# A change to a kernel

A Trainium2 kernel in Tile for eight cores. Each change is traced through the code before it is run; then its result is given, and at the end why.

## The inputs

From the reference program:

~~~python
D_MODEL = 2048
BATCH = 1
SEQ = 256
DEPTH = 2
GRID_W = 64
CTX_LEN = 256
N_MIXERS = 2
MIXER_MLA = 0
MIXER_FOURIER = 1
N_MLA_LAYERS = (DEPTH + 1) // 2
N_FNO_LAYERS = DEPTH // 2
N_HEADS = 16
Q_LORA = 512
KV_LORA = 512
QK_NOPE = 128
QK_ROPE = 64
V_DIM = 128
ROPE_BASE = 10000.0
Q_BLOCK = 128
SM_SCALE = (QK_NOPE + QK_ROPE) ** -0.5
FNO_GROUPS = 8
FNO_GROUP_DIM = D_MODEL // FNO_GROUPS
D_FF = 5632
CONV_W = 3
NORM_EPS = 1e-6
N_MOD = 6
kernel_name = "hybrid_mla_fnet_convffn_dit"
_drawn_inputs = setup_float32
def setup_float32(seed: int = 0) -> dict:
    key = jax.random.key(0)
    ks = jax.random.split(key, 20)
    nrm = jax.random.normal
    f32 = jnp.float32
    D = D_MODEL
    return {
        "x": nrm(ks[0], (BATCH, SEQ, D), f32),
        "c": nrm(ks[1], (BATCH, D), f32),
        "ctx": nrm(ks[2], (BATCH, CTX_LEN, D), f32),
        "c_ctx": nrm(ks[3], (D,), f32),
        "ada_w": nrm(ks[4], (DEPTH, D, N_MOD * D), f32) * D ** -0.5,
        "ada_b": nrm(ks[5], (DEPTH, N_MOD * D), f32) * 0.02,
        "norm1_g": 1.0 + 0.02 * nrm(ks[6], (DEPTH, D), f32),
        "norm2_g": 1.0 + 0.02 * nrm(ks[7], (DEPTH, D), f32),
        "mla_w_dqkv": nrm(ks[8], (N_MLA_LAYERS, D, Q_LORA + KV_LORA + QK_ROPE), f32) * D ** -0.5,
        "mla_q_norm_g": 1.0 + 0.02 * nrm(ks[9], (N_MLA_LAYERS, Q_LORA), f32),
        "mla_kv_norm_g": 1.0 + 0.02 * nrm(ks[10], (N_MLA_LAYERS, KV_LORA), f32),
        "mla_w_uq": nrm(ks[11], (N_MLA_LAYERS, Q_LORA, N_HEADS * (QK_NOPE + QK_ROPE)), f32) * Q_LORA ** -0.5,
        "mla_w_ukv": nrm(ks[12], (N_MLA_LAYERS, KV_LORA, N_HEADS * (QK_NOPE + V_DIM)), f32) * KV_LORA ** -0.5,
        "mla_w_o": nrm(ks[13], (N_MLA_LAYERS, N_HEADS * V_DIM, D), f32) * (N_HEADS * V_DIM) ** -0.5,
        "fno_w": nrm(ks[14], (N_FNO_LAYERS, D, D), f32) * D ** -0.5,
        "ffn_w_up": nrm(ks[15], (DEPTH, D, 2 * D_FF), f32) * D ** -0.5,
        "ffn_conv_w": nrm(ks[16], (DEPTH, CONV_W, 2 * D_FF), f32) * CONV_W ** -0.5,
        "ffn_conv_b": nrm(ks[17], (DEPTH, 2 * D_FF), f32) * 0.02,
        "ffn_w_down": nrm(ks[18], (DEPTH, D_FF, D), f32) * D_FF ** -0.5,
        "final_norm_g": 1.0 + 0.02 * nrm(ks[19], (D,), f32),
    }
def setup_float32(seed=0):
    import zlib
    import numpy as np
    out = dict(_drawn_inputs(seed))
    spreads = {}
    factors = {'norm1_g': 6.941,
     'norm2_g': 2.841,
     'mla_q_norm_g': 8.0,
     'mla_kv_norm_g': 8.0,
     'ffn_conv_b': 3.589,
     'final_norm_g': 2.922}
    for name, (base, spread) in spreads.items():
        noise = np.random.default_rng([zlib.crc32(name.encode()), seed]).standard_normal(out[name].shape)
        drawn = base * np.exp(spread * noise) if base else spread * noise
        out[name] = __import__('jax').numpy.asarray(drawn.astype(out[name].dtype))
    for name, factor in factors.items():
        out[name] = (out[name] * factor).astype(out[name].dtype)
    return out
def setup_inputs():
    return {k: jnp.asarray(v).astype(jnp.bfloat16) for k, v in setup_float32(0).items()}
~~~

## The kernel

This version passes the check below. Parts that the changes do not touch are left out, as marked.

~~~python
import numpy as np
import ml_dtypes
import contextlib
import concourse.bass as bass
import concourse.tile as tile
from concourse import mybir
BF = mybir.dt.bfloat16
F32 = mybir.dt.float32
F16 = mybir.dt.float16
ALU = mybir.AluOpType
ACTF = mybir.ActivationFunctionType
AX = mybir.AxisListType
DEP = mybir.DependencyInfo(mybir.DependencyClass.Sync, mybir.DependencyReason.DATA)
G8 = [list(range(8))]
A8 = ("core_a", "core_b", "hbm")
D = 2048
EPS = 1e-6
DFF = 5632
FF = DFF // 8
SM = 192 ** -0.5
CAP = 1100000
def input_shard_spec():
# ... lines 23 to 35 left out
def _tables():
# ... lines 37 to 58 left out
    C, S = np.cos(th) / 16.0, np.sin(th) / 16.0
# ... lines 60 to 64 left out
class _K:
    def __init__(self, tc, ins, outs):
        self.tc, self.nc, self.ins, self.outs = tc, tc.nc, ins, outs
        self.loads = []
        self.q = []
        self.pending = None
        self.ncoll = 0
    def load(self, out, in_):
        self.q.append((out, in_))
    def mark(self, name):
        self.q.append(name)
    def gate(self, ins, name):
        self.pending = ins
        self.pump(name)
    def pump(self, name):
        while True:
            e = self.q.pop(0)
            if isinstance(e, str):
                assert e == name, (e, name)
                return
            i = self.issue(*e)
            if self.pending is not None:
                self.tc.add_manual_dep(i.ins, self.pending.ins.name, DEP, reason="gate")
                self.pending = None
    def issue(self, out, in_):
# ... lines 90 to 94 left out
        for prev, m in reversed(self.loads):
            tot += m
            if tot > CAP:
                self.tc.add_manual_dep(i.ins, prev.ins.name, DEP, reason="window")
# ... lines 99 to 101 left out
    def coll(self, outs, sems):
        self.ncoll += 1
        return self.tc.collective(replica_groups=G8, shared_outs=outs, sems=sems)
    def run(self):
# ... lines 106 to 111 left out
        with contextlib.ExitStack() as st:
            P = lambda name, bufs=1: st.enter_context(tc.sbuf_pool(name=name, bufs=bufs))
# ... lines 114 to 118 left out
            ET = mybir.EngineType
            with tc.manual_schedule(engines={ET.PE, ET.Activation, ET.DVE, ET.Pool, ET.SP}):
                self.body(early_d, trig_d, late_d)
    def mm(self, shape=(128, 512), dt=F32):
        return self.psp.tile(list(shape), dt, name="mm", tag="mm")
    def sm(self, shape, dt=F32):
        return self.psm.tile(list(shape), dt, name="smt", tag="smt", bufs=2)
    def warm(self, n):
        ps = self.sm([128, 256])
        for _ in range(int(2 * n)):
            self.nc.tensor.matmul(ps[:], self.fill[:, 0:128], self.fill[:], start=True, stop=True)
    def body(self, early_d, trig_d, late_d):
        tc, nc, ins = self.tc, self.nc, self.ins
        cp, wp, tp = self.cp, self.wp, self.tp
        V, A, T, PL = nc.vector, nc.scalar, nc.tensor, nc.gpsimd
        T_ = lambda shape, dt, name, tag=None: cp.tile(list(shape), dt, name=name, tag=tag or name)
# ... lines 135 to 142 left out
        rc_ = T_([32, 128], BF, "rows_c")
        PL.dma_start(out=rc_[0:16, :], in_=ins["c"].rearrange("o (k p) -> (o k) p", p=128))
        PL.dma_start(out=rc_[16:32, :], in_=ins["c_ctx"].rearrange("(k p) -> k p", p=128))
        A.dma_start(out=early[:], in_=early_d[:, :])
        rows = T_([28, 128], BF, "rows")
        rowsB = T_([14, 128], BF, "rowsB")
        PL.dma_start(out=rows[0:4, :], in_=ins["norm1_g"].rearrange("l (t p) -> (l t) p", p=128))
        gpid = PL.partition_id()
        adab = ins["ada_b"].rearrange("l (m f) -> (l m) f", f=2048)
        for t in range(2):
            PL.dma_start(out=rows[4 + 12 * t : 16 + 12 * t, :],
                         in_=adab[:, t * 128 : t * 128 + 1920][:, bass.ds(gpid * 256, 128)])
        self.fill = early
# ... lines 156 to 158 left out
        pls = [wp.tile([128, 8, 192 + 64 * i], F16, name=f"pl{i}", tag=f"dnw{i}", bufs=1) for i in range(2)]
        rc1 = [wp.tile([128, 8, 192 + 64 * i], F16, name=f"rc1{i}", tag="dnw2" if i else "late", bufs=1) for i in range(2)]
        G = {}
        ada = {}
        def load_ada(l, m, halves=None, brk=None):
            if halves:
                hs_ = [wp.tile([128, 8, 256], BF, name="adah", tag=t, bufs=1) for t in halves]
                sl = lambda k: (hs_[k // 8], k % 8)
            else:
                w = wp.tile([128, 16, 256], BF, name="adaw", tag="adaw", bufs=3)
                sl = lambda k: (w, k)
            src = ins["ada_w"][l, :, m * 2048 : (m + 1) * 2048][:, bass.ds(pid * 256, 256)]
            src = src.rearrange("(k p) n -> p k n", p=128)
            for q in range(4):
                t, o = sl(q * 4)
                if q in (brk or {}):
                    self.mark(brk[q])
                if (l, m, q) == (0, 4, 1):
                    self.load(t[:, o : o + 2, :], src[:, 4:6, :])
                    self.mark('c')
                    self.load(t[:, o + 2 : o + 4, :], src[:, 6:8, :])
                else:
                    self.load(t[:, o : o + 4, :], src[:, q * 4 : q * 4 + 4, :])
            ada[l, m] = lambda k, c: sl(k)[0][:, sl(k)[1], c * 128 : (c + 1) * 128]
        load_ada(0, 1)
        wdq = wp.tile([128, 2, 1152], BF, name="wdq", tag="wdq", bufs=1)
        dsrc = ins["mla_w_dqkv"].rearrange("o (t p) n -> p (o t) n", p=128)
        for t in range(2):
            self.load(wdq[:, t, 0:1088], dsrc[:, t, :])
        load_ada(0, 0)
        wuq = wp.tile([128, 4, 512], BF, name="wuq")
        usrc = ins["mla_w_uq"].rearrange("o (t p) n -> p (o t) n", p=128)
        self.load(wuq[:, :, 0:384], usrc)
        wukv = wp.tile([128, 4, 512], BF, name="wukv", tag="wukv", bufs=1)
        ksrc = ins["mla_w_ukv"].rearrange("o (t p) n -> p (o t) n", p=128)
        for q0, n in ((0, 2), (2, 1), (3, 1)):
            self.load(wukv[:, q0 : q0 + n, :], ksrc[:, q0 : q0 + n, :])
            if q0 == 2:
                self.mark('a')
                self.pump('a')
        trig_o = T_([128, 2, 32], F16, "trig_o")
        trig_c = T_([128, 2, 68], F16, "trig_c")
        nc.sync.dma_start(out=trig_c[:], in_=trig_d[:, 512:648].rearrange("p (c n) -> p c n", c=2))
        for i in range(2):
            nc.sync.dma_start(out=trig_o[:, i, :], in_=trig_d[:, i * 256 : (i + 1) * 256][:, bass.ds(pid * 32, 32)])
        def load_col(w, src):
            for q in range(4):
                self.load(w[:, q * 4 : q * 4 + 4, :], src[:, q * 4 : q * 4 + 4, :])
        load_ada(0, 2)
        wo = wp.tile([128, 16, 256], BF, name="wo", tag="wo", bufs=1)
        wsrc = ins["mla_w_o"].rearrange("o (t p) n -> p (o t) n", p=128)
        load_ada(0, 4)
        for q in range(4):
            self.load(wo[:, q * 4 : q * 4 + 4, :], wsrc[:, q * 4 : q * 4 + 4, :])
        up, dn = {}, {}
        dnt = wp.tile([128, 2048], BF, name="dnt")
        def load_up(l, g, marks={}):
            c0, n, vo = ((0, 256, 256), (256, 448, 512))[g]
            w = wp.tile([128, 16, vo + n], BF, name=f"up{g}", tag=f"up{g}", bufs=1)
            wv = w[:].rearrange("p (r t) n -> p t r n", t=2)
            m = (4, 2)[g]
            i = 0
            for t in range(2):
                for r0, h in [(r0, h) for r0 in range(0, 8, m) for h in range(2)] if g or not t else [(r0, h) for h in range(2) for r0 in (0, 4)]:
                        if i in marks:
                            self.mark(marks[i])
                        i += 1
                        src = ins["ffn_w_up"][l][:, h * DFF : (h + 1) * DFF][:, bass.ds(pid * FF + c0, n)]
                        src = src.rearrange("(r t p) n -> p t r n", t=2, p=128)[:, t, r0 : r0 + m, :]
                        if (l, g, i) == (0, 0, 8):
                            self.load(wv[:, t, r0 : r0 + 2, h * vo : h * vo + n], src[:, 0:2])
                            self.mark('e')
                            self.load(wv[:, t, r0 + 2 : r0 + 4, h * vo : h * vo + n], src[:, 2:4])
                        else:
                            self.load(wv[:, t, r0 : r0 + m, h * vo : h * vo + n], src)
            up[l, g] = w
        def load_dn(l):
            src = ins["ffn_w_down"][l]
            ws = []
            for jj in range(3):
                w = wp.tile([128, 2 if jj < 2 else 1, 2048], BF, name="dnw", tag=f"dnw{jj}", bufs=1)
                for q in range(2 if jj < 2 else 1):
                    j = jj * 2 + q
                    for c in range(2):
                        cs_ = slice(c * 1024, (c + 1) * 1024)
                        self.load(w[:, q, cs_], src[j * 128 : (j + 1) * 128, cs_])
                    ws.append(w[:, q, :])
            self.load(dnt[0:64, :], src[640:704, :])
            ws.append(dnt[:])
            dn[l] = ws
        ones = T_([128, 128], BF, "ones")
        V.memset(ones[:], 1.0)
        mhalf = T_([128, 4], F32, "mhalf")
        V.memset(mhalf[:], -0.5)
        ones32 = T_([128, 128], F32, "ones32")
        PL.memset(ones32[:], 1.0)
        sst = T_([128, 4], F32, "sst")
        xsq = T_([128, 4, 256], BF, "xsq", "pT0")
        ssp = T_([128, 8], BF, "ssp")
        ssx = T_([128, 8, 8], BF, "ssx")
        for i in (2, 3, 0, 1):
            A.activation(xsq[:, i, :], xtok[:, i // 2, i % 2, :], ACTF.Square, accum_out=sst[:, i : i + 1])
        cps = self.sm([128, 32], BF)
        T.transpose(cps[:], rc_[:, :], ident[0:32, 0:32])
        cs = T_([128, 16, 2], F16, "cs")
        A.activation(cs[:].rearrange("p k v -> p v k"), cps[:].rearrange("p (v k) -> p v k", v=2), ACTF.Silu)
        A.activation(dum[:, 1:2], dum[:, 2:3], ACTF.Sqrt)
        act = T_([128, 6, 256], BF, "act")
        V.tensor_copy(ssp[:, 0:4], sst[:])
        V.tensor_tensor(ssp[:, 4:8], sst[:], ssp[:, 0:4], ALU.subtract)
        with self.coll([ssx[:]], 1) as cc:
            inc = cc.remote_dma_broadcast_einops(ssx[:], ssp[:], remote_sem=cc.sems[0], repeat="R p f -> S p R f")
            PL.dma_start(out=rowsB[4:8, :], in_=ins["mla_q_norm_g"].rearrange("l (t p) -> (l t) p", p=128))
            PL.dma_start(out=rowsB[8:12, :], in_=ins["mla_kv_norm_g"].rearrange("l (t p) -> (l t) p", p=128))
            PL.dma_start(out=rowsB[0:4, :], in_=ins["norm2_g"].rearrange("l (t p) -> (l t) p", p=128))
            PL.dma_start(out=rowsB[12:14, :], in_=ins["final_norm_g"].rearrange("(t p) -> t p", p=128))
            sel = T_([128, 2, 32], BF, "sel")
            PL.dma_start(out=sel[:], in_=self.sel_d[:, bass.ds(gpid * 64, 64)].rearrange("p (s i) -> p s i", s=2))
            cc.wait_inc(cc.sems[0], inc, acquire=[ssx[:]])
        vec = T_([128, 28], F32, "vec")
        vecB = T_([128, 14], F32, "vecB")
        n1g = lambda l: vec[:, 2 * l : 2 + 2 * l]
        n2g = lambda l: vecB[:, 2 * l : 2 + 2 * l]
        adabv = vec[:, 4:28].rearrange("p (t l m) -> p l m t", t=2, l=2)
        gg = T_([128, 4, 3], F32, "gg")
        v_kv = lambda ap: ap.rearrange("p (g r i) -> p r g i", g=2, r=8)
        v_x = lambda ap: ap.rearrange("p (r i) -> p r i", r=8)
        mods = {}
        gps = {}
        def gemv_mm(l, m, both=False):
            w = ada[l, m]
            n = 2 if both else 1
            ps = self.sm([128, 2, 2])
            for t in range(2):
                for k in range(16):
                    T.matmul(ps[:, t, 0:n], w(k, t), cs[:, k, 0:n],
                             start=k == 0, stop=k == 15)
            gps[l, m] = ps
        def gemv_part(l, m, ks):
            w = ada[l, m]
            if ks[0] == 0:
                gps[l, m] = self.sm([128, 2, 2])
            for t in range(2):
                for k in ks:
                    T.matmul(gps[l, m][:, t, 0:1], w(k, t), cs[:, k, 0:1],
                             start=k == 0 and t == 0, stop=k == 15 and t == 1)
        def gemv_add(l, m, both=False, out=None):
            ps = gps[l, m]
            o = out if out is not None else T_([128, 2, 2], F32, f"mod{l}{m}")
            b = adabv[:, l, m, :]
            if both:
                V.tensor_tensor(o[:], ps[:], b.unsqueeze(2).broadcast_to([128, 2, 2]), ALU.add)
            else:
                V.tensor_tensor(o[:, :, 0], ps[:, :, 0], b, ALU.add)
            mods[l, m] = o
            return o
        def gemv(l, m, both=False, out=None):
            gemv_mm(l, m, both)
            return gemv_add(l, m, both, out)
        def gvec(l, m, g, name, both=False, k=float(D) ** 0.5):
            o = mods[l, m]
            r = T_([128, 2, 2], F32, name)
            gs = T_([128, 2], F32, name + "s")
            V.tensor_scalar(gs[:], g, k, None, ALU.mult)
            for t in range(2):
                n = 2 if both else 1
                V.tensor_scalar(r[:, t, 0:n], o[:, t, 0:n], 1.0, gs[:, t : t + 1], ALU.add, ALU.mult)
            return r
        xps_ = []
        for g in (1, 0):
            xp = self.mm([128, 2, 256], BF)
            for s in range(2):
                for t in range(2):
                    T.transpose(xp[:, t, s * 128 : (s + 1) * 128], xtok[:, g, s, t * 128 : (t + 1) * 128], ident)
            xps_.append(xp)
        gps[0, 1] = self.sm([128, 2, 2])
        for q in range(4):
            for t in range(2):
# ... lines 337 to 341 left out
            if q == 2:
                vps = self.mm([128, 28], BF)
                T.transpose(vps[:], rows[:, :], ident[0:28, 0:28])
                V.tensor_copy(vec[:], vps[:])
# ... lines 346 to 353 left out
        with self.coll([r[:] for r in rc1] + [bpr[:]], 3) as cc:
            def wkv(t, c0):
                return wdq[:, t, c0 : c0 + 128]
            def dq(i, k):
                ev = A.copy if i else V.tensor_copy
                pl = pls[i]
                if k == 0:
                    ps = self.mm([128, 2, 256])
                    for j2 in range(2):
                        j = 2 * i + j2
# ... lines 364 to 368 left out
                else:
                    ps = self.mm()
                    c0 = 512 + (2 * i + k - 1) * 128
                    for t in range(2):
# ... lines 373 to 379 left out
            V.tensor_scalar(r1l[:], sstot[:], 1.0 / D, EPS, ALU.mult, ALU.add)
            PL.tensor_copy(wdq[:, :, 1088:1152], wdq[:, :, 1024:1088])
            PL.tensor_tensor(r1t[:], r1l[:], mhalf[:], ALU.pow)
            incs = []
            for k in range(4):
# ... lines 385 to 399 left out
            def send1(i):
                incs.append(cc.remote_dma_broadcast_einops(rc1[i][:], pls[i][:], remote_sem=cc.sems[i],
                                                           rearrange="R p S f -> S p R f"))
# ... lines 403 to 407 left out
            for v in range(2):
                V.tensor_tensor(shr[:, :, 1 - v], gps[0, 0][:, :, v], adabv[:, 0, 0, :], ALU.add)
            V.tensor_copy(xT[:], xps_[0][:])
            psB = self.sm([128, 14])
            for j in range(4):
                for t in range(2):
                    T.matmul(psB[:, 3 * j : 3 * j + 1], wdq[:, t, j * 128 : (j + 1) * 128], shr[:, t, 1:2],
                             start=t == 0, stop=t == 1)
            for j in range(5):
                c0 = 512 + j * 128
                o = 3 * j + 1 if j < 4 else 12
                for t in range(2):
                    T.matmul(psB[:, o : o + 2], wkv(t, c0), shr[:, t, :], start=t == 0, stop=t == 1)
            self.warm(1.5)
            bp = T_([128, 14], F16, "bp")
            last = V.tensor_copy(bp[:], psB[:])
            self.gate(last, 'c')
            incb = cc.remote_dma_broadcast_einops(bpr[:], bp[:], remote_sem=cc.sems[2], repeat="R p f -> S p R f")
            send1(1)
            inc0, inc = incs
            psRB = self.mm([128, 160])
            for s in range(2):
                T.matmul(psRB[:], ones32[:], dgr[:, s, 0:5, :], start=s == 0, stop=s == 1)
            rb1 = T_([128, 5, 32], F32, "rb1", "pT0")
            V.tensor_copy(rb1[:], psRB[:].rearrange("p (c i) -> p c i", i=32))
            psE = self.sm([96, 1])
            for s in range(2):
                T.matmul(psE[:], dgr[:, s, 5:8, :], ones32[:, 0:1], start=s == 0, stop=s == 1)
            epsr = T_([96, 1], F32, "epsr")
            V.tensor_copy(epsr[:], psE[:])
            qrz = {}
            for h in range(2):
                qrz[h] = T_([128, 256], F16, f"qrz{h}")
                PL.memset(qrz[h][:], 0.0)
            PL.memset(act[64:128, 5, :], 0.0)
            PL.tensor_copy(wuq[:, :, 384:512].rearrange("p j (h f) -> p j h f", h=2),
                           wuq[:, :, 0:384].rearrange("p j (h f) -> p j h f", h=2)[:, :, :, 128:192])
            cvr = T_([8, 1408], BF, "cvr", "S0")
            for (nm, r0, n) in (("ffn_conv_w", 0, 6), ("ffn_conv_b", 6, 2)):
                src = ins[nm]
                src = src.rearrange("l k (h f) -> (l k) h f", h=2) if n == 6 else src.rearrange("l (h f) -> l h f", h=2)
                PL.dma_start(out=cvr[r0 : r0 + n, 0:1280].rearrange("a (h f) -> a h f", h=2),
                             in_=src[:, :, bass.ds(gpid * FF, 640)])
                PL.dma_start(out=cvr[r0 : r0 + n, 1280:1408].rearrange("a (h f) -> a h f", h=2),
                             in_=src[:, :, bass.ds(gpid * FF + 640, 64)])
            cc.wait_inc(cc.sems[0], inc0, acquire=[rc1[0][:]])
            cc.wait_inc(cc.sems[2], incb, acquire=[bpr[:]])
            cc.wait_inc(cc.sems[1], inc, acquire=[rc1[1][:]])
        for i in range(2):
            PL.tensor_tensor(trig[:, i * 256 : (i + 1) * 256].rearrange("p (a b) -> p a b", a=4),
                             trig_c[:, i, 0:4].unsqueeze(2).broadcast_to([128, 4, 64]),
                             trig_c[:, i, 4:68].unsqueeze(1).broadcast_to([128, 4, 64]), ALU.mult)
        load_ada(0, 3)
        load_up(0, 0, {3: 'd'})
        load_up(0, 1)
        load_dn(0)
        load_ada(0, 5)
        load_ada(1, 1)
        load_ada(1, 0)
        late = wp.tile([128, 1536], BF, name="late", tag="late", bufs=1)
        self.load(late[:, 0:512], late_d[:, :])
        fno = wp.tile([128, 16, 256], BF, name="fno", tag="wo", bufs=1)
        load_col(fno, ins["fno_w"].rearrange("o (t p) n -> p (o t) n", p=128))
        load_ada(1, 2, halves=("wdq", "wukv"), brk={1: 'f'})
        load_ada(1, 4, halves=("wuq", "adax"), brk={1: 'g'})
        load_ada(1, 3, brk={1: 'h'})
        load_up(1, 0, {3: 'i'})
        load_up(1, 1)
        load_dn(1)
        load_ada(1, 5)
        self.mark('j')
        rcq = T_([128, 8, 128], F16, "rcq")
        rck = wp.tile([128, 8, 320], F16, name="rck", tag="up1", bufs=1)
        with self.coll([rcq[:], rck[:]], 2) as cc:
            vps = self.sm([128, 14], BF)
            T.transpose(vps[:], rowsB[:, :], ident[0:14, 0:14])
            V.tensor_copy(vecB[:], vps[:])
            for g in range(3):
                base = 4 if g == 0 else 8
                V.tensor_copy(gg[:, :, g], vecB[:, base : base + 4])
            csq = T_([128, 384], BF, "csq")
            cg = T_([128, 12, 32], F16, "cg", "x2")
            m2q = T_([128, 128], F16, "m2q")
            m2k = T_([128, 320], F16, "m2k")
            bs = T_([128, 14], F32, "bs")
            V.tensor_reduce(bs[:], bpr[:].rearrange("p r c -> p c r"), AX.X, ALU.add)
            brb = T_([128, 448], F16, "brb")
            V.tensor_tensor(brb[:, 0:384].rearrange("p (j g i) -> p j g i", j=4, g=3),
                            bs[:, 0:12].rearrange("p (j g) -> p j g", g=3).unsqueeze(3).broadcast_to([128, 4, 3, 32]),
                            rb1[:, 2:5, :].unsqueeze(1).broadcast_to([128, 4, 3, 32]), ALU.mult)
            V.tensor_tensor(brb[:, 384:448].rearrange("p (g i) -> p g i", g=2),
                            bs[:, 12:14].unsqueeze(2).broadcast_to([128, 2, 32]), rb1[:, 3:5, :], ALU.mult)
            psA = [self.mm([128, 192 + 64 * i]) for i in range(2)]
            def rowsum(i):
                for r in range(8):
                    T.matmul(psA[i][:], ident, rc1[i][:, r, :], start=r == 0, stop=False)
            def rowshift(i):
                T.matmul(psA[i][:], ident, brb[:, 192 * i : 448 if i else 192], start=False, stop=True)
                A.activation(csq[:, i * 192 : (i + 1) * 192], psA[i][:, 0:192], ACTF.Square)
            def colgain(i):
                V.tensor_tensor(cg[:, i * 6 : i * 6 + 6, :], psA[i][:, 0:192].rearrange("p (a i) -> p a i", i=32),
                                gg[:, i * 2 : i * 2 + 2, :].rearrange("p j g -> p (j g)").unsqueeze(2).broadcast_to([128, 6, 32]),
                                ALU.mult)
            rowsum(0)
            rowsum(1)
            rowshift(0)
            rowshift(1)
            colgain(0)
            psC = self.sm([96, 1])
            for j in range(4):
                T.matmul(psC[:], csq[:, j * 96 : (j + 1) * 96], ones[:, 0:1], start=j == 0, stop=j == 3)
            krx = T_([128, 32], F16, "krx")
            V.tensor_tensor(krx[:], psA[1][:, 224:256], rb1[:, 1, :], ALU.mult)
            r2l = T_([96, 1], F32, "r2l")
            r2 = T_([96, 1], F32, "r2")
            A.activation(r2l[:], psC[:], ACTF.Sqrt, bias=epsr[:], scale=1.0 / 512)
            A.activation(dum[:, 1:2], dum[:, 2:3], ACTF.Exp)
            psK = self.sm([128, 32])
            T.matmul(psK[:], rotT, krx[:], start=True, stop=True)
            colgain(1)
            V.reciprocal(r2[:], r2l[:])
            dg2 = T_([96, 96], F32, "dg2")
            V.tensor_scalar(dg2[:], ident[0:96, 0:96], r2[:], None, ALU.mult)
            psR = self.mm([128, 96])
            T.matmul(psR[:], ones32[0:96, :], dg2[:], start=True, stop=True)
            V.tensor_tensor(m2k[:, 256:288], psA[1][:, 192:224], rb1[:, 0, :], ALU.mult)
            t3 = T_([128, 2, 32], F32, "t3")
            V.tensor_tensor(t3[:, 0, :], krx[:], trig_o[:, 0, :], ALU.mult)
            V.tensor_tensor(t3[:, 1, :], psK[:], trig_o[:, 1, :], ALU.mult)
            V.tensor_tensor(m2k[:, 288:320], t3[:, 0, :], t3[:, 1, :], ALU.add)
            cgv = cg[:].rearrange("p (j g) i -> p j g i", g=3)
            V.tensor_tensor(m2q[:].rearrange("p (j i) -> p j i", j=4), cgv[:, :, 0, :],
                            psR[:, 0:32].unsqueeze(1).broadcast_to([128, 4, 32]), ALU.mult)
# ... lines 541 to 544 left out
            inck = cc.remote_dma_broadcast_einops(rck[:], m2k[:], remote_sem=cc.sems[1], repeat="R p f -> S p R f")
            PL.memset(dnt[64:128, :], 0.0)
            self.warm(6.5)
            gemv_mm(0, 2)
# ... lines 549 to 552 left out
            qn = {}
            qps = self.mm([128, 256])
            for j in range(4):
                T.matmul(qps[:], wuq[:, j, 384:512], cq(j), start=j == 0, stop=j == 3)
            qr = T_([128, 256], F16, "qr")
            A.activation(qr[:], qps[:], ACTF.Copy, scale=SM)
            def qproj(h):
                ps = self.mm([128, 256])
                for j in range(4):
                    T.matmul(ps[:], wuq[:, j, h * 192 : h * 192 + 128], cq(j), start=j == 0, stop=j == 3)
                qn[h] = T_([128, 256], F16, f"qn{h}")
                A.activation(qn[h][:], ps[:], ACTF.Copy, scale=SM)
            qproj(0)
            rot_ps = self.sm([128, 256])
            T.matmul(rot_ps[:], rotT, qr[:], start=True, stop=True)
            t1 = tp.tile([128, 256], F32, name="t1", tag="a0", bufs=3)
            t2 = tp.tile([128, 256], F32, name="t2", tag="a1", bufs=2)
# ... lines 570 to 578 left out
        def conv_mm():
            cvv = T_([128, 11, 8], F32, "cvv")
            cvp = self.sm([128, 11, 8], BF)
            for ct in range(11):
                o = 1280 if ct == 10 else (ct % 2) * 640 + (ct // 2) * 128
                T.transpose(cvp[:, ct, :], cvr[:, o : o + 128], ident[0:8, 0:8])
            cvp_.append((cvv, cvp))
        def conv_ev():
            cvv, cvp = cvp_[0]
            V.tensor_copy(cvv[:], cvp[:])
            self.cw = lambda l, k, ct: cvv[:, ct, l * 3 + k : l * 3 + k + 1]
            self.cb = lambda l, ct: cvv[:, ct, 6 + l : 7 + l]
            for l in range(2):
                csum[l] = T_([128, 11], F32, f"csum{l}")
                V.tensor_reduce(csum[l][:], cvv[:, :, l * 3 : l * 3 + 3], AX.X, ALU.add)
# ... lines 594 to 596 left out
        for j in range(4):
            PL.tensor_copy(ckvc[:, j, :, :], rck[:, :, j * 64 : j * 64 + 64])
        ckv = lambda j: rck[:, :, j * 64 : j * 64 + 64]
        kn = {}
        def kproj(h):
            ps = self.mm()
            for j in range(4):
                T.matmul(ps[:], wukv[:, j, h * 256 : h * 256 + 128], ckv(j), start=j == 0, stop=j == 3)
            kn[h] = T_([128, 512], F16, f"kn{h}")
            A.copy(kn[h][:], ps[:])
# ... lines 607 to 615 left out
        def scores(b):
            h, qt = b
            ps = self.mm()
            qs = slice(qt * 128, (qt + 1) * 128)
            T.matmul(ps[:], qn[h][:, qs], kn[h][:], start=True, stop=False)
            T.matmul(ps[:], qrz[h][:, qs], rope, start=False, stop=True)
            pss[b] = ps
        def soft1(b):
            nm = tp.tile([128, 1], F32, name="nm", bufs=4)
            V.tensor_reduce(nm[:], pss[b][:], AX.X, ALU.max, negate=True)
            p = tp.tile([128, 512], BF, name="p", bufs=4)
            su = tp.tile([128, 1], F32, name="su", bufs=4)
            A.activation(p[:], pss[b][:], ACTF.Exp, bias=nm[:], accum_out=su[:])
            ps_[b], nms[b] = p, su
        def soft2(b):
            ri = tp.tile([128, 1], F32, name="ri", bufs=4)
            V.reciprocal(ri[:], nms[b][:])
            dgs[b] = tp.tile([128, 128], BF, name="dg", bufs=4)
            PL.tensor_scalar(dgs[b][:], ident, ri[:], None, ALU.mult)
        def soft3(b):
            pt = self.mm([128, 4, 128])
            for kt in range(4):
                T.matmul(pt[:, kt, :], ps_[b][:, kt * 128 : (kt + 1) * 128], dgs[b][:], start=True, stop=True)
            pts[b] = pt
        def soft4(b):
            h, qt = b
            qs = slice(qt * 128, (qt + 1) * 128)
            (A.copy if qt else V.tensor_copy)(pTs[h][:, :, qs], pts[b][:])
        def vproj(kp):
            ps = self.mm([128, 2, 256])
            for k2 in range(2):
                kt = kp * 2 + k2
                for j in range(4):
                    T.matmul(ps[:, k2, :], ckvc[:, j, 2 * kt : 2 * kt + 2, :], vr(j),
                             start=j == 0, stop=j == 3)
            return ps
        def recv_bufs(l):
            return ([T_([128, 8, 258], BF, f"h2r{l}{t}", f"{'BA'[l]}{t}") for t in range(2)], T_([128, 8, 2], BF, f"ssr{l}"))
# ... lines 654 to 662 left out
        def pv(h):
            ops = self.mm([128, 256])
            for kt in range(4):
                T.matmul(ops[:], vt[:, kt, h * 128 : (h + 1) * 128], pTs[h][:, kt, :], start=kt == 0, stop=kt == 3)
            last = (A.copy if h else V.tensor_copy)(om[h][:], ops[:])
            if h:
                self.gate(last, 'e')
            return cc.remote_dma_broadcast_einops(oall[h][:], om[h][:], remote_sem=cc.sems[h],
                                                  repeat="R p f -> S p R f")
# ... lines 672 to 688 left out
        def colproj(w, src, pp, done, mid=None):
            for h in range(2):
                for t in range(2):
                    for r in range(8):
                        T.matmul(pp[t][:], w[:, 2 * r + h, t * 128 : (t + 1) * 128], src[h][:, r, :],
                                 start=h == 0 and r == 0, stop=h == 1 and r == 7)
                    if mid:
                        mid(h, t)
                    if h:
                        done(t)
        cw_ = lambda *a: self.cw(*a)
        cb_ = lambda *a: self.cb(*a)
        def ssq_tok(sq):
            ps = self.sm([128, 2])
            for s in range(2):
                for t in range(2):
                    T.matmul(ps[:, s : s + 1], sq[:, t, s * 128 : (s + 1) * 128], ones[:, 0:1],
                             start=t == 0, stop=t == 1)
            return ps
        def rstd_tok(view, name, root=False):
            tot = T_([128, 2], F32, name + "t")
            V.tensor_reduce(tot[:], view.rearrange("p r s -> p s r"), AX.X, ALU.add)
            r = T_([128, 2], F32, name)
            if root:
                V.reciprocal(r[:], tot[:])
                A.activation(r[:], r[:], ACTF.Sqrt)
                return r
            tote = T_([128, 2], F32, name + "e")
            V.tensor_scalar(tote[:], tot[:], D * EPS, None, ALU.add)
            PL.tensor_tensor(r[:], tote[:], mhalf[:, 0:2], ALU.pow)
            return r
        def ffn(l, proj, g1, res, x, Gm, gate, out, gap1, gap2, gap3, post, late_gate=None, tail=None, stack=None, cc=None):
            pay = [T_([128, 258], BF, f"h2p{l}{t}") for t in range(2)]
            for t in range(2):
                V.memset(pay[t][:, 257:258], 0.0)
            rcv, ssr_ = h2bufs[l]
            rG = T_([128, 2, 256], F32, f"rG{l}", "pT0")
            gG = T_([128, 2, 1], F32, f"gG{l}")
            V.tensor_tensor(gG[:], g1[:, :, 0:1], Gm[:, :, 0:1], ALU.mult)
            for t in range(2):
                V.tensor_scalar(rG[:, t, :], res(t), Gm[:, t, 0:1], None, ALU.mult)
            def shift():
                for t in range(2):
                    V.tensor_copy(pay[t][:, 256:257], mods[l, 3][:, t, 0:1])
            if l == 0:
                shift()
            ssy = T_([128, 2], BF, f"ssy{l}")
            sq = tp.tile([128, 2, 256], BF, name="sqx", tag="sqx")
            with contextlib.ExitStack() as own:
                own, sems = stack, (range(2, 5), range(5, 8))[l]
                pp = [self.mm([128, 256]) for _ in range(2)]
                incs = []
                def done(t):
                    V.scalar_tensor_tensor(pay[t][:, 0:256], pp[t][:], gG[:, t, :], rG[:, t, :], ALU.mult, ALU.add)
                    if l == 1 and t == 0:
                        gemv_part(1, 3, range(12, 16))
                        gemv_add(1, 3)
                        shift()
                    incs.append(cc.remote_dma_broadcast_einops(rcv[t][:], pay[t][:], remote_sem=cc.sems[sems[t]],
                                                               repeat="R p f -> S p R f"))
                    V.scalar_tensor_tensor(x[:, t, :], pp[t][:], g1[:, t, 0:1], res(t), ALU.mult, ALU.add)
                    A.activation(sq[:, t, :], x[:, t, :], ACTF.Square)
                proj(pp, done)
                inc = incs[0]
                self.warm(2)
                ps = ssq_tok(sq)
                self.gate(V.tensor_copy(ssy[:], ps[:]), 'fj'[l])
                inc2 = cc.remote_dma_broadcast_einops(ssr_[:], ssy[:], remote_sem=cc.sems[sems[2]], repeat="R p f -> S p R f")
                for t in range(2):
                    cc.wait_inc(cc.sems[sems[t]], inc, acquire=[rcv[t][:]])
                cc.wait_inc(cc.sems[sems[2]], inc2, acquire=[ssr_[:]])
                own.close()
            for f in gap1:
                f()
            if tail:
                for t in range(2):
                    V.tensor_scalar(xF[:, t, :], x[:, t, :], fg[:, t : t + 1], None, ALU.mult)
            rt = rstd_tok(ssr_[:], f"rf{l}")
            dgf = T_([128, 2, 2, 128], BF, f"dgf{l}", "dgf")
            for s in range(2):
                V.tensor_scalar(dgf[:, 0, s, :], ident, rt[:, s : s + 1], None, ALU.mult)
            for s in range(2):
                V.scalar_tensor_tensor(dgf[:, 1, s, :], ident, rt[:, s : s + 1], dgf[:, 0, s, :], ALU.mult, ALU.subtract)
            sv, ups = {}, {}
            def up_mm(cts, t):
                cts = cts if isinstance(cts, (list, range)) else [cts]
                if t == 0:
                    for ct in cts:
                        ups[ct] = self.mm([128, 257])
                m = (8, 2, 4)[(len(cts) > 1) + (cts[0] == 0 and len(cts) > 1)]
                for r0 in range(0, 8, m):
                    for ct in cts:
                        g, o = (0, (ct % 2) * 256 + (ct // 2) * 128) if ct < 4 else (1, 384 if ct == 10 else (ct % 2) * 512 + (ct // 2 - 2) * 128)
                        for r in range(r0, r0 + m):
                            T.matmul(ups[ct][:], up[l, g][:, 2 * r + t, o : o + 128], rcv[t][:, r, 0:257],
                                     start=t == 0 and r == 0, stop=t == 1 and r == 7)
            up_mm([0, 2, 1, 3], 0)
            up_mm(0, 1)
            rps = self.sm([128, 256])
            for i in range(2):
                T.matmul(rps[:], ones[:], dgf[:, i, :, :].rearrange("p s f -> p (s f)"), start=i == 0, stop=i == 1)
            rb = T_([128, 256], F32, f"rb{l}", "kn1")
            A.copy(rb[:], rps[:])
            st, m0s, a1s = {}, {}, {}
            def conv1(ct):
                ps = ups[ct]
                v = tp.tile([128, 258], F32, name="vt_", bufs=3)
                V.tensor_tensor(v[:, 1:257], ps[:, 0:256], rb[:], ALU.mult)
                V.tensor_scalar(v[:, 0:258:257], ps[:, 256:257].broadcast_to([128, 2]), -1.0, None, ALU.mult)
                bb = tp.tile([128, 1], F32, name="bb", bufs=4)
                V.scalar_tensor_tensor(bb[:], ps[:, 256:257], csum[l][:, ct : ct + 1], cb_(l, ct), ALU.mult, ALU.add)
                a0 = tp.tile([128, 256], F32, name="a0", tag="a0", bufs=3)
                A.activation(a0[:], v[:, 1:257], ACTF.Identity, scale=cw_(l, 1, ct), bias=bb[:])
                if ct < 10:
                    m0s[ct] = tp.tile([128, 256], F32, name="m0", bufs=2)
                    A.activation(m0s[ct][:], v[:, 0:256], ACTF.Copy, scale=cw_(l, 0, ct))
                st[ct] = (v, a0)
            def convp(ct):
                if ct < 10:
                    a1s[ct] = tp.tile([128, 256], F32, name="a1", tag="a1", bufs=2)
                    PL.tensor_tensor(a1s[ct][:], st[ct][1][:], m0s[ct][:], ALU.add)
            def conv2(ct):
                v, a0 = st[ct]
                if ct < 10:
                    a1 = a1s[ct]
                else:
                    a1 = tp.tile([128, 256], F32, name="a1", tag="a1", bufs=2)
                    V.scalar_tensor_tensor(a1[:], v[:, 0:256], cw_(l, 0, ct), a0[:], ALU.mult, ALU.add)
                a2 = tp.tile([128, 256], BF, name="a2", bufs=5)
                V.scalar_tensor_tensor(a2[:], v[:, 2:258], cw_(l, 2, ct), a1[:], ALU.mult, ALU.add)
                sv[ct] = a2
                if ct == 10:
                    sg = tp.tile([64, 256], BF, name="sgt", bufs=1)
                    A.activation(sg[:], a2[64:128, :], ACTF.Silu)
                    sv["g", ct] = sg
                elif ct % 2:
                    sg = tp.tile([128, 256], BF, name="sg", bufs=2)
                    A.activation(sg[:], a2[:], ACTF.Silu)
                    sv["g", ct] = sg
            def conv3(ct):
                if ct == 10:
                    V.tensor_tensor(act[0:64, 5, :], sv[10][0:64, :], sv["g", ct][:], ALU.mult)
                elif ct % 2:
                    V.tensor_tensor(act[:, ct // 2, :], sv[ct - 1][:], sv["g", ct][:], ALU.mult)
            for ct in range(11):
                if ct == 5:
                    PL.tensor_copy(up[l, 1][:, :, 448:512], up[l, 1][:, :, 896:960])
                if ct == 4:
                    up_mm(range(4, 9), 0)
                    up_mm(9, 0)
                    up_mm([4, 5], 1)
                elif ct and ct != 5:
                    up_mm(ct, 1)
                if ct == 9:
                    up_mm(10, 0)
                conv1(ct)
                if ct > 0:
                    convp(ct - 1)
                if ct > 1:
                    conv2(ct - 2)
                if ct > 2:
                    conv3(ct - 3)
            conv2(9)
            conv2(10)
            conv3(9)
            conv3(10)
            yp = T_([128, 8, 256], BF, f"yp{l}0", "S0")
            if l == 0:
                yb = wp.tile([128, 16, 960], BF, name="yrb", tag="up1", bufs=1)
                yb = yb[:].rearrange("p a b -> p (a b)")
                yr, yr1 = (yb[:, i * 2048 : i * 2048 + 2048] for i in range(2))
                yr = yr.rearrange("p (r f) -> p r f", r=8)
                yr1 = yr1.rearrange("p (u r f) -> p u r f", u=2, r=8)
            else:
                yr = T_([128, 8, 256], BF, f"yr{l}0", "B0")[:]
                yr1 = T_([128, 2, 8, 128], BF, f"yr{l}1", "B1")[:]
            yp1 = T_([128, 2, 8, 128], BF, f"yp{l}1", "S1")
            parts = [(yp[:], yr)] + [(yp1[:, u, :, :], yr1[:, u, :, :]) for u in range(2)]
            Wd = dn[l]
            sums = {}
            SL = ((0, slice(0, 256)), (1, slice(0, 128)), (1, slice(128, 256)))
            def ysum_mm(i, s=None):
                sl = SL[i][1]
                cs_ = slice(s * 128, s * 128 + 128) if s is not None else slice(0, sl.stop - sl.start)
                ps = self.mm([128, cs_.stop - cs_.start])
                for r in range(8):
                    T.matmul(ps[:], ident, parts[i][1][:, r, cs_], start=r == 0, stop=r == 7)
                sums[i, s] = (SL[i][0], cs_ if s is not None else sl, ps)
            def ysum_ev(i, s=None):
                t, sl, ps = sums[i, s]
                V.scalar_tensor_tensor(out[:, t, sl], ps[:], gate[:, t, 0:1], x[:, t, sl], ALU.mult, ALU.add)
                post(t, sl)
            def ysum(i, s=None):
                ysum_mm(i, s)
                ysum_ev(i, s)
            with contextlib.ExitStack() as ystack:
                if tail:
                    cc = ystack.enter_context(self.coll([p[1] for p in parts] + tail.outs, 9))
                else:
                    cc = ystack.enter_context(self.coll([p[1] for p in parts] + late_outs(), 9))
                    self.fcc, self.fstack = cc, ystack.pop_all()
                dps, incs = {}, []
                def send(i):
                    incs.append(cc.remote_dma_broadcast_einops(parts[i][1], parts[i][0], remote_sem=cc.sems[i],
                                                               rearrange="R p S f -> S p R f"))
                def down_mm(t, s2, js):
                    if js[0] == 0:
                        dps[s2] = self.mm([128, 2, 256])
                    ps = dps[s2]
                    for q in range(2):
                        f0 = (s2 * 2 + q) * 256 + t * 128
                        for j in js:
                            T.matmul(ps[:, q, :], Wd[j][:, f0 : f0 + 128], act[:, j, :],
                                     start=j == 0 and q == 0, stop=j == 5 and q == 1)
                for js in ((0, 1, 2), (3,)):
                    for s2 in range(4):
                        down_mm(0, s2, js)
                if tail:
                    A.activation(dum[:, 1:2], dum[:, 2:3], ACTF.Sqrt)
                for s2 in range(4):
                    down_mm(0, s2, (4, 5))
                    (V.tensor_copy if s2 % 2 else A.copy)(yp[:, s2 * 2 : s2 * 2 + 2, :], dps[s2][:])
                send(0)
                for u in range(2):
# ... lines 913 to 917 left out
                    for i, (q0, n) in enumerate(((0, 4), (4, 2), (6, 2)) if u else ((0, 4), (4, 4))):
                        ps = self.mm([128, n, 128])
                        for q in range(n):
                            f0 = (q0 + q) * 256 + 128
# ... lines 922 to 926 left out
                    if l == 0 and u == 0:
                        lv = late[:, 0:1024].rearrange("p (t k b) -> p t k b", t=2, b=2)
                        PL.tensor_copy(lv[:, 1, :, 0], lv[:, 0, :, 0])
                        PL.tensor_scalar(lv[:, 1, :, 1], lv[:, 0, :, 1], -1.0, None, ALU.mult)
                    elif l == 0:
                        PL.tensor_scalar(late[:, 1024:1536].rearrange("p (t n) -> p t n", t=2),
                                         late[:, 0:1024].rearrange("p (t n) -> p t n", t=2)[:, :, 256:512], -1.0, None, ALU.mult)
                if l == 0:
# ... lines 935 to 983 left out
        def late_outs():
            fall.extend(T_([128, 8, 256], BF, f"fall{t}", f"B{t}") for t in range(2))
            h2bufs[1] = recv_bufs(1)
            return [ssr[:]] + [f[:] for f in fall] + [r[:] for r in h2bufs[1][0]] + [h2bufs[1][1][:]]
        def mod1(m, g=None):
            def f():
                gemv(1, m)
                if g is not None:
                    G[m] = gvec(1, m, g, f"G{m}b")
            return f
# ... lines 994 to 996 left out
        sqf = tp.tile([128, 2, 256], BF, name="sqx", tag="sqx")
        def hf_ev(t):
            return V.tensor_scalar(hf[:, t, :], x2[:, t, :], G[1][:, t, 0:1], None, ALU.mult)
        def post0(t, sl):
            A.activation(sqf[:, t, sl], x2[:, t, sl], ACTF.Square)
# ... lines 1002 to 1015 left out
        for s in range(2):
            ps = self.mm()
            for t in range(2):
                T.matmul(ps[:], hf[:, t, s * 128 : (s + 1) * 128], csd[:, t, :], start=t == 0, stop=t == 1)
# ... lines 1020 to 1030 left out
        for t in range(2):
            ps = self.mm([128, 256])
            for s in range(2):
                T.matmul(ps[:], abt[t][:, s, 0, :], csd[:, s, 0:256], start=s == 0, stop=False)
# ... lines 1035 to 1057 left out
        sqe = tp.tile([128, 2, 256], BF, name="sqx", tag="sqx")
        gF = T_([128, 2], F32, "gF")
        xF = T_([128, 2, 256], F32, "xF", "pT1")
        def tail_prep():
            gemv(1, 5, out=mod15)
        def post1(t, sl):
            A.activation(sqe[:, t, sl], x4[:, t, sl], ACTF.Square)
        fsp = [T_([128, 2], BF, f"fsp{s}") for s in range(2)]
        fsr = [T_([128, 8, 2], BF, f"fsr{s}") for s in range(2)]
        PC = ((0, 0), (0, 1), (1, 0), (1, 1))
        fp = [T_([128, 128], BF, f"fpay{i}", (None, "om0", "om1", "fm0")[i]) for i in range(4)]
        frA = wp.tile([128, 2, 8, 128], BF, name="frA", tag="wo", bufs=1)
        fr = [frA[:, 0, :, :], frA[:, 1, :, :]]
        fr += [wp.tile([128, 8, 128], BF, name=f"frcv{t}", tag=t, bufs=1)[:] for t in ("late", "wuq")]
# ... lines 1072 to 1075 left out
        class Tail:
            outs = [f[:] for f in fsr] + fr
            def xg(_, e):
                t, sl, ps = e
                V.scalar_tensor_tensor(xg[:, t, sl], ps[:], gF[:, t : t + 1], xF[:, t, sl], ALU.mult, ALU.add)
            def gf(_):
                V.tensor_tensor(gF[:], mod15[:, :, 0], fg[:], ALU.mult)
            def tr(_, i):
                s, t = PC[i]
                tps = self.mm([128, 128], BF)
                T.transpose(tps[:], xg[:, t, s * 128 : s * 128 + 128], ident)
                return tps
            def prep(self_, i):
                A.copy(fp[i][:], self_.tr(i)[:])
            def ev3(_, tps):
                V.tensor_copy(fp[3][:], tps[:])
            def send(_, cc, i):
                fin[i] = cc.remote_dma_broadcast_einops(fr[i], fp[i][:], remote_sem=cc.sems[3 + i], repeat="R p f -> S p R f")
            def ssq_mm(_, s):
                ps = self.sm([128, 1])
                for t in range(2):
                    T.matmul(ps[:], sqe[:, t, s * 128 : (s + 1) * 128], ones[:, 0:1], start=t == 0, stop=t == 1)
                return ps
            def ssq_ev(_, cc, s, ps):
                V.tensor_scalar(fsp[s][:, 0:1], ps[:], D * EPS / 8, None, ALU.add)
                fin[4 + s] = cc.remote_dma_broadcast_einops(fsr[s][:], fsp[s][:], remote_sem=cc.sems[7 + s], repeat="R p f -> S p R f")
            def ssq(self_, cc, s):
                self_.ssq_ev(cc, s, self_.ssq_mm(s))
            def rt1(_, cc, s):
                cc.wait_inc(cc.sems[7 + s], fin[4 + s], acquire=[fsr[s][:]])
                self.tot = T_([128, 1], F32, f"rtlt{s}")
                V.tensor_reduce(self.tot[:], fsr[s][:], AX.XY, ALU.add)
            def rt2(_, s):
                rts[s] = T_([128, 1], F32, f"rtl{s}")
                V.reciprocal(rts[s][:], self.tot[:])
                A.activation(rts[s][:], rts[s][:], ACTF.Sqrt)
            def finish(self_, cc):
                ots = [[T_([128, 4, 256], BF, f"ot{s}{c}", f"{'SA'[c]}{s}") for c in range(2)] for s in range(2)]
                def scale(i, c, act=False):
                    s, t = PC[i]
                    o, f = ots[s][c][:, :, t * 128 : t * 128 + 128], fr[i][:, 4 * c : 4 * c + 4, :]
                    if act:
                        A.activation(o, f, ACTF.Copy, scale=rts[s][:])
                    else:
                        V.tensor_scalar(o, f, rts[s][:], None, ALU.mult)
                def store(s, c):
                    (A if s and c else nc.sync).dma_start(out=od[:, s, 4 * c : 4 * c + 4, :], in_=ots[s][c][:])
                def wait(i):
                    cc.wait_inc(cc.sems[3 + i], fin[i], acquire=[fr[i]])
# ... lines 1125 to 1141 left out
        def shift_part(h, t):
            if (h, t) in ((0, 1), (1, 0)):
                gemv_part(1, 3, range(8, 12) if h else range(8))
        ffn(1, lambda *a: colproj(fno, fall, *a, shift_part), mods[1, 2], lambda t: x2[:, t, :], x3, G[4], mod15, x4,
            [], [], [], post1, tail_prep, Tail(), fstack, fcc)
def kernel(tc: tile.TileContext, ins: dict, outs: list) -> None:
    _K(tc, ins, outs).run()
~~~

## The check

Each version is built for the chip and then run in the instruction-level simulator with its race detector on. The run must end, and the outputs must be finite and agree with the reference within bounds. A version can fail by a data race, a semaphore race, a deadlock, NaN or inf, wrong values, a read of memory that it has not written, or a refusal by the build. The simulator fills memory that was never written with NaN and refuses most reads of bytes that still belong to an earlier tile. Tile gives a tile its slot at its first write; tiles of one tag take their slots in the order in which the code first writes them, while other ready work may be reordered; a deadlock over slots is found when the kernel is built.

## Change 1, to the kernel above

~~~diff
--- before.py
+++ after.py
@@ -225,9 +225,9 @@
                         i += 1
                         src = ins["ffn_w_up"][l][:, h * DFF : (h + 1) * DFF][:, bass.ds(pid * FF + c0, n)]
                         src = src.rearrange("(r t p) n -> p t r n", t=2, p=128)[:, t, r0 : r0 + m, :]
-                        if (l, g, i) == (0, 0, 8):
+                        if (l, g, i) in ((0, 0, 8), (1, 0, 3)):
                             self.load(wv[:, t, r0 : r0 + 2, h * vo : h * vo + n], src[:, 0:2])
-                            self.mark('e')
+                            self.mark('ei'[l])
                             self.load(wv[:, t, r0 + 2 : r0 + 4, h * vo : h * vo + n], src[:, 2:4])
                         else:
                             self.load(wv[:, t, r0 : r0 + m, h * vo : h * vo + n], src)
@@ -471,7 +471,7 @@
         load_ada(1, 2, halves=("wdq", "wukv"), brk={1: 'f'})
         load_ada(1, 4, halves=("wuq", "adax"), brk={1: 'g'})
         load_ada(1, 3, brk={1: 'h'})
-        load_up(1, 0, {3: 'i'})
+        load_up(1, 0)
         load_up(1, 1)
         load_dn(1)
         load_ada(1, 5)
@@ -774,7 +774,7 @@
                 cts = cts if isinstance(cts, (list, range)) else [cts]
                 if t == 0:
                     for ct in cts:
-                        ups[ct] = self.mm([128, 257])
+                        ups[ct] = (self.sm if ct == 10 else self.mm)([128, 257])
                 m = (8, 2, 4)[(len(cts) > 1) + (cts[0] == 0 and len(cts) > 1)]
                 for r0 in range(0, 8, m):
                     for ct in cts:
@@ -836,11 +836,10 @@
                 if ct == 4:
                     up_mm(range(4, 9), 0)
                     up_mm(9, 0)
+                    up_mm(10, 0)
                     up_mm([4, 5], 1)
                 elif ct and ct != 5:
                     up_mm(ct, 1)
-                if ct == 9:
-                    up_mm(10, 0)
                 conv1(ct)
                 if ct > 0:
                     convp(ct - 1)
~~~

### Trace

1. The diff, hunk by hunk.
 - `load_up`: the split-load branch now also covers `(1, 0, 3)`; the mark becomes `'ei'[l]`. Touches tile `up0`, the load queue and marks e and i.
 - `load_up(1, 0)`: the marks dict `{3: 'i'}` goes.
 - `up_mm`: `ups[10]` comes from `self.sm` (tag `smt`, `bufs=2`, pool `psm`) instead of `self.mm` (tag `mm`, pool `psp`).
 - The conv loop: `up_mm(10, 0)` moves from `ct == 9` to `ct == 4`, between `up_mm(9, 0)` and `up_mm([4, 5], 1)`.

2. Which iteration gets the split? For g=0, `m = (4, 2)[0]` = 4. At t=0 the order is `for h in range(2) for r0 in (0, 4)`: (0,0), (4,0), (0,1), (4,1). `i += 1` runs before the test, so i=3 is the third load: r0=0, h=1. The pieces are r 0:2 and 2:4 of `src`, whose r extent is m=4; destination rows r0..r0+2 and r0+2..r0+4. Together they write what the single load wrote. For l=0, i=8 is still the eighth load, with `'ei'[0]` = 'e'.

3. Does mark i still occur once, in sequence? Formerly `marks[3]` fired before the increment, ahead of the fourth load. It now fires in the middle of the third. Neighbours are h (inside `load_ada(1, 3)`) and j (after `load_ada(1, 5)`), so the order h, i, j holds and `assert e == name` is met. The load that moves behind the gate is half a third load, and the loads before i shrink by half a load.

4. Could the delayed half-load form a cycle? It enters the queue after mark i, issued by the next pump, j, where the fourth load already was. Gate j is `self.gate(V.tensor_copy(ssy[:], ps[:]), 'fj'[l])` in ffn(1), before that layer's `up_mm` reads `up[1, 0]`. The pump consumes entries up to j, and the first one gets the pending dependency on a gate instruction. The gate for i itself is in left-out lines; it precedes j. The load at its head depends only on an earlier instruction, and the matmuls reading `up0` come later. No cycle is visible. The window dependency in `issue` counts bytes; smaller loads leave that rule intact.

5. Is the `sm` tile large enough? [128, 257] F32 is 1028 bytes per partition, under a 2 KiB bank; the Trainium skill (PSUM) limits one matmul output to a bank. PSUM slots pad to a bank, and [128, 256] F32 already uses `sm`.

6. Slots of `smt`, two. In ffn the `sm` users are: `warm(2)`, `ssq_tok`, gap1 items, then `rps`, then now `ups[10]`. `rps` is read by `A.copy(rb[:], rps[:])` before the conv loop, so it is free. `ups[10]` first writes at ct=4 and takes a slot until `conv1(10)`. Are there other `sm` tiles between? In the printed lines from ct=4 to ct=10 there are none: `conv1`, `convp`, `conv2` and `conv3` use SBUF. `gap2` and `gap3` run after the loop or in left-out lines; one remaining slot would serve sequential users. `gps[1, 3]` of `shift_part` is consumed by `gemv_add(1, 3)` in `done`, before this.

7. Slots of `mm`. The number of `mm` buffers is left out. At ct=4 the passing code holds `ups[4..8]` and `ups[9]`, six tiles, after 0–3. With `smt` at two banks, at most six `mm` banks fit in the eight. The `ups[9]` allocation therefore waits for `ups[3]`, read by `conv1(3)`, already issued. The new code adds no `mm` tile; it removes one. At ct=9 the old `ups[10]` needed `ups[4]` freed; that wait disappears.

8. Does the early `up_mm(10, 0)` read ready data? It reads `up[l, 1]` at o=384, columns 384:512. Columns 448:512 are written by `PL.tensor_copy(up[l, 1][:, :, 448:512], up[l, 1][:, :, 896:960])`, issued at `ct == 5`. The old call at ct=9 came after it. The new call at ct=4 precedes it in program order. Tile orders accesses by traced order, so this read goes first and the copy waits for it (WAR).

9. What lies in 448:512 at that time? For g=1, `n, vo` = 448, 512, so loads fill 0:448 and 512:960. Columns 448:512 receive nothing from `load_up`. The tile is a fresh `wp.tile` under tag `up1`; no other printed line writes that gap. Thus t=0 for ct=10 reads stationary columns 64..127 never written in this tile: NaN, or bytes of an earlier tile (`rck` uses `up1`, then `yrb`).

10. Does any line fill it earlier? The t=1 call at ct=10 comes after the copy, but it adds to a t=0 partial already formed. `act` and `dnt` memsets cover other tiles. In layer 0 the read occurs on every schedule, since traced order is fixed by the Python loop.

11. Weighing: the load split, marks and `sm` slot hold. The moved `up_mm(10, 0)` reads unwritten or stale columns of `up1`, certain and first met in ffn(0). The forecast is a refused read of memory not written in that tile, ahead of any NaN in an output.

Verdict before the run: it reads memory that it has not written, or goes out of bounds (chance of passing: 4 in 100).

### Result

The version read memory that it had not written, or went out of bounds.

~~~text
concourse.bass_interp.WorkerFailure: Worker process crashed during simulation: 1 (exit code 1), 2 (exit code 1), 3 (exit code 1), 4 (exit code 1), 5 (exit code 1), 6 (exit code 1), 7 (exit code 1), 8 (exit code 1)
Worker 1 raised RuntimeError: Attempt to read data for sbuf tensor up1_435 (id: 61) accessed memory that's potentially conflicting with
- rck_456 (line 480, id: 82)
(The other workers' errors are in this exception's `raised`, and on stderr.)
~~~

## Trying a fix

Steps 8 and 9 found it. The refused read of `up1_435` is `up_mm(10, 0)` reaching columns 448:512, whose bytes still belong to `rck_456` of line 480, the earlier holder of tag `up1`. The copy filling those columns must be traced before that call.

~~~diff
--- before.py
+++ after.py
@@ -832,5 +832,5 @@
                     V.tensor_tensor(act[:, ct // 2, :], sv[ct - 1][:], sv["g", ct][:], ALU.mult)
             for ct in range(11):
-                if ct == 5:
+                if ct == 4:
                     PL.tensor_copy(up[l, 1][:, :, 448:512], up[l, 1][:, :, 896:960])
                 if ct == 4:
~~~

The copy now precedes every ct=10 matmul in both layers, so Tile makes them wait for it. Its source columns come from the same `up1` loads, queued ahead of mark f in layer 0 and mark j in layer 1, before the loop. The copy only moves ahead of `convp(3)` on Pool, which those loads do not need. Two `smt` slots suffice for `rps` and `ups[10]`. The remaining risk is a left-out line around mark i. Chance of passing: 90 in 100.

The patched version passed the check.

The run confirms the patch, which was not run on a chip, as a cure: the copy is traced before `up_mm(10, 0)`. The split load, the moved mark and `ups[10]` in `self.sm` stay, none tested alone. The t=0 call now also waits for the copy of the t=1 rows, which only `up_mm(10, 1)` needs, and for their loads. The printed lines show no second place to mend.

## Why change 1 failed

The rule is in the code: `load_up` with n=448, vo=512 writes 0:448 and 512:960 of a `up1` tile, and a read gains a dependency only on writes traced before it. Before the change the call at `ct == 9` followed the copy at `ct == 5`.

A row is 1920 bytes and the gap is its bytes 896:1024; the earlier tile covers 5120 bytes per partition, so of the rows that t=0 reads it overlaps the gap in rows 0 and 2.

A chip would be harmed too (not run): the code makes stale bytes the t=0 half of the weights of the 64 gate channels of ct=10, whose result is multiplied into `act[0:64, 5, :]`.

The trace in hindsight. Steps 8 to 10 decided it and reached the real cause. Step 9's "no other printed line writes that gap" is false as worded: the Pool copy that step 8 quotes writes it, later, at `ct == 5`. Step 2 gives t=0 the wrong order: with `if g or not t`, t=0 takes the first list, r0 outer and h inner, so the loads are (0,0), (0,1), (4,0), (4,1) and the third, the one split, is r0=4, h=0, in r rows 4:6 and 6:8; its conclusion, that the two pieces write what the single load wrote, still holds. Step 9's choice between NaN and an earlier tile is settled by the message for the refused read alone: `rck`. The patched version keeps the split load, the moved mark and `ups[10]` in `self.sm`, so its pass settles for the simulator the doubts of steps 2 to 7. Step 4 rested on the left-out gate for i, step 6 on left-out users of `sm`, and step 7 on an unprinted `mm` buffer count.

To carry over. When a read is moved earlier in traced order, compare everything it reads with the writes still traced before it, on-chip copies as well as loads.
